# A change to a kernel

A Trainium2 kernel in raw Bass. Each change is traced through the code before it is run; then its result is given, and at the end why.

## The inputs

From the reference program:

~~~python
D_MODEL = 1024
BATCH = 1
SEQ = 256
DEPTH = 2
CHUNK = 64
PLE_DIM = 256
RMS_EPS = 1e-6
LRU_WIDTH = D_MODEL // 2
LRU_BLOCKS = 8
LRU_BLOCK = LRU_WIDTH // LRU_BLOCKS
CONV_WIDTH = 4
LRU_C = 8.0
ATT_HEADS = 8
ATT_HEAD_DIM = 64
ATT_WIDTH = ATT_HEADS * ATT_HEAD_DIM
IDX_HEADS = 8
IDX_DIM = 64
MAX_TOP_K = 256
Q_BLOCK = 128
N_BUCKETS = 32
MAX_DISTANCE = 128
EV_SPLIT = (LRU_WIDTH, LRU_WIDTH, ATT_WIDTH, ATT_WIDTH, ATT_WIDTH, IDX_HEADS * IDX_DIM, IDX_DIM, IDX_HEADS)
EV_IN = LRU_WIDTH * 2 + ATT_WIDTH * 3 + IDX_HEADS * IDX_DIM + IDX_DIM + IDX_HEADS
EV_OUT = LRU_WIDTH + ATT_WIDTH
RET_HEADS = 8
RET_QK_DIM = D_MODEL // RET_HEADS
RET_V_DIM = 2 * D_MODEL // RET_HEADS
RET_QK_WIDTH = RET_HEADS * RET_QK_DIM
RET_V_WIDTH = RET_HEADS * RET_V_DIM
OD_SPLIT = (RET_QK_WIDTH, RET_QK_WIDTH, RET_V_WIDTH, RET_V_WIDTH)
OD_IN = 2 * RET_QK_WIDTH + 2 * RET_V_WIDTH
ROPE_BASE = 10000.0
GN_EPS = 1e-5
N_GROUPS = 4
EXPERTS_PER_GROUP = 8
TOP_K_EXPERTS = 2
~~~

The reference program's inputs, by name, type and shape:

~~~text
x: float32 [1, 256, 1024]
p: float32 [2, 1, 256, 256]
rel_bias: float32 [32, 8]
mix_norm_g: float32 [2, 1024]
ffn_norm_g: float32 [2, 1024]
ple_norm_g: float32 [2, 1024]
ev_w_in: float32 [1, 1024, 3144]
ev_conv_w: float32 [1, 4, 512]
ev_conv_b: float32 [1, 512]
ev_lru_wa: float32 [1, 8, 64, 64]
ev_lru_ba: float32 [1, 512]
ev_lru_wx: float32 [1, 8, 64, 64]
ev_lru_bx: float32 [1, 512]
ev_lru_lambda: float32 [1, 512]
ev_q_norm_g: float32 [1, 64]
ev_k_norm_g: float32 [1, 64]
ev_w_out: float32 [1, 1024, 1024]
od_w_in: float32 [1, 1024, 6144]
od_gn_g: float32 [1, 2048]
od_w_out: float32 [1, 2048, 1024]
moe_w_group: float32 [2, 1024, 4]
moe_w_expert: float32 [2, 1024, 32]
moe_w_gate: float32 [2, 32, 1024, 512]
moe_w_up: float32 [2, 32, 1024, 512]
moe_w_down: float32 [2, 32, 512, 1024]
ple_w_up: float32 [2, 256, 1024]
ple_w_gate: float32 [2, 1024, 1024]
~~~

## The kernel

This version passes the check below. Parts that the changes do not touch are left out, as marked.

~~~python
from contextlib import ExitStack
import concourse.bass as bass
from concourse import mybir
ALU = mybir.AluOpType
ACT = mybir.ActivationFunctionType
F32 = mybir.dt.float32
I32 = mybir.dt.int32
BF16 = mybir.dt.bfloat16
AX = mybir.AxisListType.X
ds = bass.ds
P = 128
D = 1024
KD = D // P
S = 256
NT = S // P
BLK = 512
SLOT = KD * BLK
RING = 6
NSLOT = 10
DEPTH = 3
SPARE = RING
EARLY = 4
TAIL = NSLOT * SLOT + 2336
NH = 8
HD = 64
CH = 64
TOPK = 64
TOP = 2
NE = 32
LAST = NE - 1
NG = 4
EPG = NE // NG
FF = 512
KF = FF // P
PAIRS = 2 * S
TOK = 32
UNITS = S // TOK
QUARTERS = 4
QD = D // QUARTERS
VD = 256
EPS = 1e-6
GN_EPS = 1e-5
GELU_C = 0.7978845608028654
BANKS = 8
VECS = 82
KEPT = 4 * P + PAIRS + 2 * NE + EPG + NH + VECS
REL0 = S - 1
MASK = -1.0e30
TAKEN = -3.0e38
OUTSIDE = -1.0e38
class Loads:
    def __init__(self):
        even = [("iq", 0), ("q", 1), ("xa", 2), ("k", 3), ("ga", 4), ("v", 5), ("out0", 0), ("out1", 1)]
        odd = [("gate0_0", 7), ("gate0_1", 9), ("rq0", 0), ("rq1", 1), ("rk0", 2), ("rk1", 3), ("rv0", 4), ("rv1", 5),
               ("rv2", 0), ("rv3", 1), ("rg0", 2), ("rg1", 3), ("rg2", 4), ("rg3", 5)]
        odd += [(f"rout{c}", c) for c in range(4)]
        self.plain = [even, odd, [("gate1_0", 7), ("gate1_1", 2)]]
        self.at, self.turn, used = {}, {}, [0] * (NSLOT + 1)
        for name, slot in sum(self.plain, [("up0", NSLOT), ("up1", NSLOT)]):
            used[slot] += not name.startswith("gate")
            self.at[name], self.turn[name] = slot, used[slot]
GATE, UP, DOWN = range(3)
AHEAD = (GATE, DEPTH)
LENT = (UP, DEPTH)
EXPERT_SLOTS = [[[2, 3, 4], [5, 9, 8], [0, 7, 1]], [[4, 5, 9], [8, 0, 1], [7, 2, 3]]]
def ring_turn(kind, e):
    return e % DEPTH if kind != GATE or e < DEPTH else (e - 1) % DEPTH
def earlier(l, kind, j):
    apart = DEPTH if kind == GATE else LAST
    return l * sum(ring_turn(kind, e) == j for e in range(NE) if e != apart)
ROTATED = ("rq0", "rq1", "rk0", "rk1")
PRODUCTS = "a", "c", "b", "d", "a2", "b2", "c2"
HALF = KD // 2
SEVEN = ("rk0", "rk1", "rv0", "rv1", "rv2", "rv3")
LAST_BANKS = {"last_b": "yT3_0", "last_d": "yT3_1", "last_c": "gain1"}
GATE_LAG, BACK_LAG = 2, 4
HEAD_STEPS = NH + BACK_LAG
# ... lines 78 to 82 left out
    after = lambda l: [f"{w}{l}_{t}{i}" for t in range(2) for w in ("hT", "gate") for i in range(2)]
# ... lines 84 to 117 left out
    bank, turn, used = {}, {}, [0] * BANKS
# ... lines 119 to 131 left out
        bank[name], turn[name] = b, used[b]
    return bank, turn
def trunk(nc, x, ple_norm_g, ev_w_in, ev_w_out, od_w_in, od_w_out, moe_w_gate, moe_w_up, moe_w_down, ple_w_up,
          ple_w_gate, l_kept, l_bias, l_index, l_lru, l_route, l_p, c_rope, c_decay, out):
    loads = Loads()
    JOBS = pe_jobs()
    assert len(set(JOBS)) == len(JOBS)
    BANK, TURN = banks_of(JOBS)
    bias_scratch = nc.dram_tensor("bias_scratch", (NH, BLK), F32).ap()
    bias_copies = nc.dram_tensor("bias_copies", (P, NH * BLK), F32).ap()
    with ExitStack() as ctx:
        def sb(name, shape, dt=F32):
            return ctx.enter_context(nc.sbuf_tensor(name, shape, dt))
        def sem(name):
            return ctx.enter_context(nc.semaphore(name))
# ... lines 147 to 155 left out
        ident, before, ones, headmean = (cmain[:, i * P:(i + 1) * P] for i in range(4))
# ... lines 157 to 181 left out
        ps = ctx.enter_context(nc.psum_tensor("ps", [P, BANKS, 512], F32))
        def view(off, *dims, base=arena):
            n = 1
            for d in dims:
                n *= d
            assert base is not arena or off + n <= 18720, off + n
            v = base[:, off:off + n]
            names = "abcd"[:len(dims)]
            if len(dims) == 1:
                return v
            return v.rearrange(f"p ({' '.join(names)}) -> p {' '.join(names)}", **dict(zip(names, dims)))
        xT2 = xT[:, :, :].rearrange("p k s -> p (k s)")
        lent = h[:, :, :].rearrange("p t d -> p (t d)").rearrange("p (k n) -> p k n", k=KD // 2)
        def held(i, k, cols):
            return big[:, i * SLOT:i * SLOT + k * cols].rearrange("p (k n) -> p k n", k=k)
        def slot(name, k, cols):
            return held(loads.at[name], k, cols)
        R = 0
# ... lines 200 to 237 left out
        def out_quarters():
            return [held(loads.at[f"rout{2 + i}"], HALF, D)[:, :, BLK * j:BLK * j + BLK] for i in range(2) for j in range(2)]
# ... lines 240 to 261 left out
        shareT = view(o, S); o += 256
        yb = view(o, QD); o += 256
        landed = [sem(f"landed{i}") for i in range(NSLOT + 1)]
        weights_landed = [[sem(f"{w}_landed{j}") for w in ("gate", "up", "down")] for j in range(DEPTH)]
# ... lines 266 to 295 left out
        usq_ready, uroot_ready = sem("usq_ready"), sem("uroot_ready")
        ya_ready = sem("ya_ready")
        max_ready, exp_ready, probs_ready = sem("max_ready"), sem("exp_ready"), sem("probs_ready")
        h_ready = sem("h_ready")
        rlog_ready, rexp_ready = sem("rlog_ready"), sem("rexp_ready")
        assign_ready = sem("assign_ready")
        info_ready, rk_ready, wgt_ready = sem("info_ready"), sem("rk_ready"), sem("wgt_ready")
        dgain_ready = sem("dgain_ready")
        apart_ready, pick_begun, pick_ready = sem("apart_ready"), sem("pick_begun"), sem("pick_ready")
        first_pick = sem("first_pick")
        weigh_begun, share_ready = sem("weigh_begun"), sem("share_ready")
        picked_full, gu_full, share_full, y_full = (sem("picked_full"), sem("gu_full"), sem("share_full"), sem("y_full"))
        tanh_done, share_taken, y_taken = sem("tanh_done"), sem("share_taken"), sem("y_taken")
        xturn_done, xe_ready, gated_done, hid_done, hidT_ready = (sem("xturn_done"), sem("xe_ready"), sem("gated_done"),
                                                                  sem("hid_done"), sem("hidT_ready"))
        combined = sem("combined")
        ple_scaled = sem("ple_scaled")
        sig_ready, sig_used = sem("sig_ready"), sem("sig_used")
        rot_parts, rot_ready = sem("rot_parts"), sem("rot_ready")
        inner_ready = sem("inner_ready")
        out_sums_ready, out_tiles_ready, out_parts_used = sem("out_sums_ready"), sem("out_tiles_ready"), sem("out_parts_used")
        sums_ready, tiles_ready, values_ready = sem("sums_ready"), sem("tiles_ready"), sem("values_ready")
        gn_ready, gn_root = sem("gn_ready"), sem("gn_root")
        gtanh_ready, gtanh_used, ret_y_ready = sem("gtanh_ready"), sem("gtanh_used"), sem("ret_y_ready")
        ro_ready = sem("ro_ready")
        def bank(name):
            return ps[:, BANK[name], :]
        def full(eng, name):
            eng.wait_ge(bank_full[BANK[name]], TURN[name])
        def emptied(name, ins):
            ins.then_inc(bank_free[BANK[name]], 1)
        def taken(eng, name):
            eng.wait_ge(bank_free[BANK[name]], TURN[name])
        def units(l, e):
            return UNITS * (NE * l + 1) + e * UNITS
        def pick_units(l, e):
            return UNITS * (NE + 1) * l + e * UNITS
        def done(l, e):
            return UNITS * NE * l + e * UNITS
        class Steps:
            def __init__(self, eng, sem):
                self.eng, self.sem, self.n = eng, sem, 0
            def __call__(self, ins):
                self.n += 1
                ins.then_inc(self.sem, 1)
            def sync(self):
                self.eng.wait_ge(self.sem, self.n)
        def bc(ap, axis, shape):
            return ap.unsqueeze(axis).to_broadcast(shape)
        even = ev_w_in[0].rearrange("(k p) n -> p k n", p=P)
        oddw = od_w_in[0].rearrange("(k p) n -> p k n", p=P)
        COL = {"xa": 0, "ga": 512, "q": 1024, "k": 1536, "v": 2048, "iq": 2560}
# ... lines 348 to 350 left out
        RELEASE = {"iq": "iq1", "q": "q1", "xa": "xa1", "k": "k1", "ga": "ga1", "v": "v1", "out1": "out_11",
# ... lines 352 to 356 left out
        def product_of(m, t):
            return rkraw[:, t, :] if m < 2 else rv[:, t, (m - 2) * 512:(m - 1) * 512]
        def quarters(m):
            w = held(loads.at[SEVEN[m]], KD, BLK)
            return [w[:, HALF * i:HALF * i + HALF, VD * j:VD * j + VD] for i in range(2) for j in range(2)]
        BLOCK_READ = {"out0": 1, "rout0": 2, "rout1": 3}
        block = ctx.enter_context(nc.Block())
        @block.sync
        def _(sync):
# ... lines 366 to 383 left out
            def read_by(name):
                if name in BLOCK_READ:
                    sync.wait_ge(block_read, BLOCK_READ[name])
                else:
                    full(sync, RELEASE[name])
            def expert_read(l, kind, e):
                sync.wait_ge(y_full if kind == DOWN else gu_full, units(l, e) + UNITS)
            def slot_free(i):
                if i in holder:
                    how, *what = holder[i]
                    how(*what)
            def plain(name):
                i = loads.at[name]
                slot_free(i)
                dst, src = source(name)
                if name.startswith("gate"):
                    for n in range(2):
                        sync.dma_start(dst[:, 2 * n:2 * n + 2, :], src[:, 2 * n:2 * n + 2, :]).then_inc(
                            gate_piece_landed[2 * int(name[6]) + n], 16)
                else:
                    sync.dma_start(dst, src).then_inc(landed[i], 16)
                holder[i] = read_by, name
            def expert(l, kind, e, j):
                w = (eg, eu, ed)[kind][l]
                dst = held(EXPERT_SLOTS[l][j][kind], *((KF, D) if kind == DOWN else (KD, BLK)))
                sync.dma_start(dst.unsqueeze(1), w[:, ds(e, 1), :, :]).then_inc(weights_landed[j][kind], 16)
            def last_halves(l, kind):
                k = (KF if kind == DOWN else KD) // 2
                dst = held(EXPERT_SLOTS[l][LAST % DEPTH][kind], *((KF, D) if kind == DOWN else (KD, BLK)))
                for i in range(2):
                    sync.dma_start(dst[:, i * k:(i + 1) * k, :], (eg, eu, ed)[kind][l][:, LAST, i * k:(i + 1) * k, :]).then_inc(
                        half_landed[kind - 1][i], 16)
            def arena_free(l):
                if l:
                    full(sync, "yT3_1")
                else:
                    taken(sync, "logit1_3")
# ... lines 421 to 437 left out
            for l in range(2):
# ... lines 439 to 459 left out
                sync.dma_start(held(SPARE, KD, BLK), eg[l][:, AHEAD[1], :, :]).then_inc(spare_landed, 16)
                sync.wait_ge(h_seeded, QUARTERS * (l + 1))
                sync.dma_start(lent, eu[l][:, LENT[1], 0:KD // 2, :]).then_inc(lent_landed, 16)
                full(sync, f"up{l}_11")
# ... lines 464 to 495 left out
        def _(pe):
            next_job = [0]
            def begin(name):
                j = next_job[0]
                assert JOBS[j] == name, (JOBS[j], name)
                next_job[0] += 1
                if TURN[name] > 1:
                    pe.wait_ge(bank_free[BANK[name]], TURN[name] - 1)
                return bank(name)
            def end(name, ins):
                ins.then_inc(bank_full[BANK[name]], 1)
            def arrived(name):
                pe.wait_ge(landed[loads.at[name]], 16 * loads.turn[name])
                return name
            def transposes(name, sources, base=0):
                b = begin(name)
                for i, src in enumerate(sources):
                    ins = nc.tensor.transpose(b[:, i * P:(i + 1) * P], src, ident)
                end(name, ins)
            def features(names, w, rhs):
                for half, name in enumerate(names):
                    b = begin(name)
                    for i in range(2):
                        m = 2 * half + i
                        for k in range(KD):
                            ins = nc.tensor.matmul(b[:, i * S:(i + 1) * S], w[:, k, m * P:(m + 1) * P], rhs[:, k, :],
                                                   start=k == 0, stop=k == KD - 1)
                    end(name, ins)
            def tokens(names, w, first=0):
                for t, name in enumerate(names, first):
                    b = begin(name)
                    for k in range(KD):
                        ins = nc.tensor.matmul(b, xT[:, k, t * P:(t + 1) * P], w[:, k, :], start=k == 0,
                                               stop=k == KD - 1)
                    end(name, ins)
            def rows(name, lhs, blocks, kper, tiles=range(NT)):
                part = held_rows(name, tiles, kper)
                for i, blk in enumerate(blocks):
                    part(lhs, blk, i * kper, kper * len(blocks))
            def held_rows(name, tiles=range(NT), kper=4, ended=True):
                banks = {}
                def part(lhs, blk, k0, kt):
                    pieces = blk.startswith("gate")
                    w = slot(blk if pieces else arrived(blk), kper, D)
                    for t in tiles:
                        jobs = [f"{name}_{t}{half}" for half in range(2)]
                        turns = [(half, kk) for half in range(2) for kk in range(kper)]
                        if pieces and k0 == 0:
                            turns = [(half, kk) for kk in range(kper) for half in range(2)]
                        for half, kk in turns:
                            job, k = jobs[half], k0 + kk
                            if k == 0:
                                banks[job] = begin(job)
                            if pieces and half == 0 and kk % 2 == 0:
                                pe.wait_ge(gate_piece_landed[k // 2], 16 * (int(blk[4]) + 1))
                            ins = nc.tensor.matmul(banks[job], lhs(k, t), w[:, kk, half * 512:(half + 1) * 512],
                                                   start=k == 0, stop=k == kt - 1)
                            if k == kt - 1 and ended:
                                end(job, ins)
                    if blk in BLOCK_READ:
                        ins.then_inc(block_read, 1)
                return part
            def gain_rows(l):
                b = begin(f"gain{l}")
                pe.wait_ge(dgain_ready, l + 1)
                for q in range(QUARTERS):
                    ins = nc.tensor.matmul(b[TOK * q:TOK * q + TOK, 0:QD], ones[:, 0:TOK], dgain[:, 2 * q:2 * q + 2, :],
                                           start=True, stop=True)
                end(f"gain{l}", ins)
# ... lines 565 to 600 left out
            def head_means(names, srcs):
                for i, (name, src) in enumerate(zip(names, srcs)):
                    b = begin(name)
                    taken(pe, src)
                    end(name, nc.tensor.matmul(b, headmean, sq[:, i, :], start=True, stop=True))
# ... lines 606 to 656 left out
            def moe(l):
                def embed(t, half, k):
                    name = f"up{l}_{t}{half}"
                    w = slot(f"up{l}", 2, D)
                    ins = nc.tensor.matmul(bank(name) if k else begin(name), pT[:, l, k, t * P:(t + 1) * P],
                                           w[:, k, half * 512:(half + 1) * 512], start=k == 0, stop=k == 1)
                    if k:
                        end(name, ins)
                def turn_rows(t):
                    pe.wait_ge(xn_ready, NT * (2 * l + 1) + t + 1)
                    for c in range(2):
                        transposes(f"ffnT{l}_{t}{c}", [xn_t[:, t, k * P:(k + 1) * P] for k in range(4 * c, 4 * c + 4)])
                def route(t):
                    for c in range(2):
                        taken(pe, f"ffnT{l}_{t}{c}")
                    b = begin(f"route{l}_{t}")
                    for k in range(KD):
                        ins = nc.tensor.matmul(b[:, 0:NG + NE], xT[:, k, t * P:(t + 1) * P], wroute[:, l, k, :],
                                               start=k == 0, stop=k == KD - 1)
                    end(f"route{l}_{t}", ins)
                def settled(b):
                    pe.wait_ge(bank_free[b], max(TURN[j] for j in JOBS[:next_job[0]] if BANK[j] == b))
# ... lines 679 to 696 left out
                A = assign[:, 2].rearrange("p t g e -> p t (g e)")
# ... lines 698 to 702 left out
                end(f"count{l}", nc.tensor.matmul(b[:, 96:96 + NE], before, A[:, 1, :], start=False, stop=True))
                def gather(ready, by):
                    if ready is not None:
                        pe.wait_ge(pick_ready, ready)
                    for t in range(NT):
                        for q in range(QUARTERS):
                            ins = nc.tensor.matmul(ps[TOK * q:TOK * q + TOK, 4, 0:QD], pick[:, t, :],
                                                   xn_t[:, t, q * QD:(q + 1) * QD], start=t == 0, stop=t == NT - 1)
                    ins.then_inc(picked_full, by)
                def weights(kind, n, j, e=None):
                    if (kind, e) == AHEAD:
                        pe.wait_ge(spare_landed, 16 * (l + 1))
                        return held(SPARE, KD, BLK)
                    if kind == GATE and e is None:
                        j = (j - 1) % DEPTH
                    elif e is not None:
                        n = n if kind != GATE or e < DEPTH else (e - 1) // DEPTH
                        j = ring_turn(kind, e)
                    if kind == GATE or e != LAST:
                        pe.wait_ge(weights_landed[j][kind], 16 * earlier(l, kind, j) + 16 + n * 16)
                    return held(EXPERT_SLOTS[l][j][kind], *((KF, D) if kind == DOWN else (KD, BLK)))
                def gate_up(nn, j, by, e=None):
                    w = [weights(kind, n, j, e).rearrange("p k (b h n) -> p k h b n", b=2, h=2)
                         for kind, n in ((GATE, nn[0]), (UP, nn[1]))]
# ... lines 727 to 730 left out
                    for k in range(KD):
                        if e == LAST and k % (KD // 2) == 0:
                            pe.wait_ge(half_landed[0][k // (KD // 2)], 16 * (l + 1))
                        for i in range(4):
                            ins = nc.tensor.matmul(ps[TOK * i:TOK * i + TOK, 5, 0:2 * P].rearrange("p (b n) -> p b n", b=2),
                                                   xe[:, k, :], (low if k < KD // 2 else w)[i // 2][:, k, i % 2],
                                                   start=k == 0, stop=k == KD - 1)
                    ins.then_inc(gu_full, by)
                def turn_share(by):
                    for t in range(NT):
                        for q in range(QUARTERS):
                            ins = nc.tensor.matmul(ps[TOK * q:TOK * q + TOK, 6, t * P:(t + 1) * P], share[:, t, :], ident,
                                                   start=True, stop=True)
                    ins.then_inc(share_full, by)
                def down(nn, j, by, peeled=None):
                    if peeled == 0:
                        taken(pe, f"up{l}_11")
                    wd = weights(DOWN, nn[1], j, peeled)
                    for k in range(KF):
                        if peeled == LAST and k % (KF // 2) == 0:
                            pe.wait_ge(half_landed[1][k // (KF // 2)], 16 * (l + 1))
                        for q in range(QUARTERS):
                            ins = nc.tensor.matmul(ps[TOK * q:TOK * q + TOK, 7, 0:QD], hidT[:, k, :],
                                                   wd[:, k, q * QD:(q + 1) * QD], start=k == 0, stop=k == KF - 1)
                    ins.then_inc(y_full, by)
                def combine(by):
                    for t in range(NT):
                        for q in range(QUARTERS):
                            ins = nc.tensor.matmul(ps[:, q, t * QD:(t + 1) * QD], shareT[TOK * q:TOK * q + TOK, t * P:(t + 1) * P],
                                                   yb[TOK * q:TOK * q + TOK, :], start=False, stop=True,
                                                   skip_group_check=True)
                    ins.then_inc(combined, by)
                def step(e, n, j, peeled=None):
                    u, p = units(l, e), pick_units(l, e)
                    pe.wait_ge(xe_ready, u + UNITS)
                    gate_up(n, j, UNITS, peeled)
                    gather(p + 2 * UNITS, UNITS)
                    pe.wait_ge(share_ready, done(l, e) + UNITS)
                    turn_share(UNITS)
                    pe.wait_ge(hidT_ready, u + UNITS)
                    down(n, j, UNITS, peeled)
                    pe.wait_ge(share_taken, u + UNITS)
                    pe.wait_ge(y_taken, u + UNITS)
                    if peeled == 0:
                        pe.wait_ge(h_seeded, QUARTERS * (l + 1))
                    combine(UNITS)
                def chunks(e, n, j, peeled=None):
                    with pe.Fori(1, UNITS + 1) as c:
                        u = units(l, e)
                        gather(pick_units(l, e) + c, 1)
                        pe.wait_ge(xe_ready, u + c)
                        gate_up(n, j, 1, peeled)
                        pe.wait_ge(share_ready, done(l, e) + c)
                        turn_share(1)
                        pe.wait_ge(hidT_ready, u + c)
                        down(n, j, 1, peeled)
                        pe.wait_ge(share_taken, u + c)
                        pe.wait_ge(y_taken, u + c)
                        combine(1)
                def experts(one):
                    for e in range(EARLY):
                        one(e, (e // DEPTH, e // DEPTH), e % DEPTH, e)
                    with pe.Fori(0, (LAST - EARLY) // DEPTH) as it:
                        for j in range(DEPTH):
                            one(it * DEPTH + EARLY + j, (it + (EARLY - 1 + j) // DEPTH, it + (EARLY + j) // DEPTH),
                                (EARLY + j) % DEPTH)
                    one(LAST, (LAST // DEPTH, LAST // DEPTH), LAST % DEPTH, LAST)
                def after():
                    def turn_sums(t):
                        pe.wait_ge(h_ready, NT * (3 * l + 1) + t + 1)
                        for c in range(2):
                            transposes(f"hT{l}_{t}{c}", [h[:, t, k * P:(k + 1) * P] for k in range(4 * c, 4 * c + 4)])
                    turn_sums(0)
                    for t in range(NT):
                        for c in range(2):
                            taken(pe, f"hT{l}_{t}{c}")
                        part = held_rows(f"gate{l}", (t,))
                        for i in range(2):
                            part(lambda k, t: xT[:, k, t * P:(t + 1) * P], f"gate{l}_{i}", 4 * i, 8)
                            if (t, i) == (0, 0):
                                turn_sums(1)
                            if (l, t, i) == (0, 1, 0):
                                first_rows(0)
                embed(1, 1, 0)
                settled(4)
                pe.wait_ge(first_pick, l + 1)
                gather(None, UNITS)
                embed(1, 1, 1)
                for b in (5, 6):
                    settled(b)
                for q in range(1, QUARTERS):
                    begin(f"acc{l}_{q}")
                    pe.sem_inc(bank_full[BANK[f"acc{l}_{q}"]], 1)
                pe.wait_ge(info_ready, l + 1)
                count = pe.value_load(most[0:1, l:l + 1], min_val=0, max_val=S)
                at = next_job[0]
                pe.br_cond(count < TOK + 1, on_true=f"narrow{l}", on_false=f"wide{l}")
                with nc.body(f"narrow{l}", valid_engines=[pe.engine]):
                    experts(step)
                    onward = pe.mark_branch_hint_location()
                    after()
                    pe.br(f"combined{l}").branch_hint(onward)
                with nc.body(f"wide{l}", valid_engines=[pe.engine]):
                    next_job[0] = at
                    pe.wait_ge(h_seeded, QUARTERS * (l + 1))
                    experts(chunks)
                    after()
                    pe.br(f"combined{l}")
                nc.switch_bb(f"combined{l}")
            def first_rows(t):
                pe.wait_ge(xn_ready, NT * 2 + t + 1)
                for c in range(2):
                    transposes(f"mixT1_{t}{c}", [xn_t[:, t, k * P:(k + 1) * P] for k in range(4 * c, 4 * c + 4)])
            moe(0)
            for t in range(NT):
                for c in range(2):
                    taken(pe, f"mixT1_{t}{c}")
                for w in ROTATED[:2]:
                    tokens([f"{w}_{t}"], slot(arrived(w), KD, BLK), t)
                if t == 0:
                    first_rows(1)
            def turn_rotated(i):
                for t in range(NT):
                    n = 2 * i + t
                    pe.wait_ge(rot_ready, n + 1)
                    transposes(f"{ROTATED[i]}T_{t}", [rotd[:, n % 2, j * P:(j + 1) * P] for j in range(4)])
            def products(m):
# ... lines 858 to 862 left out
                for i in PRODUCTS:
# ... lines 864 to 868 left out
                    for k in range(HALF):
                        ins = nc.tensor.matmul(b, lhs[:, k, :], rhs[:, k, :], start=k == 0 and len(i) == 1, stop=k == HALF - 1,
                                               skip_group_check=True)
                    end(name, ins)
# ... lines 873 to 886 left out
            def out_block(c):
                for t in range(NT):
                    taken(pe, f"yT{c}_{t}")
                routs(lambda k, t: yT[k // 4][:, k % 4, t * P:(t + 1) * P], f"rout{c}", 4 * c, 8)
# ... lines 891 to 922 left out
            def out_product(job, lhs, rhs, fresh=True):
                b = begin(job) if fresh else bank(job)
                for k in range(HALF):
                    ins = nc.tensor.matmul(b, lhs[:, k, :], rhs[:, k, :], start=k == 0 and fresh, stop=k == HALF - 1,
                                           skip_group_check=True)
                end(job, ins)
# ... lines 929 to 943 left out
        def _(act):
            a = Steps(act, act_step)
            sc = nc.scalar
            def load(dst, src, s):
                act.dma_start(dst, src).then_inc(s, 16)
            load(kept[:, :], l_kept, const_loaded)
            load(view(R + 3072, NH + BLK)[0:NE, :], l_bias, table_loaded)
            def norm(i, ready, tiles=range(NT)):
                for t in tiles:
                    act.wait_ge(*ready(t))
                    sc.activation(xn[:, t * D:(t + 1) * D], h[:, t, :], ACT.Square,
                                  accum_out=nrm[:, t:t + 1]).then_inc(sumsq_ready, 1)
            def copy_out(name, dst, src, scale=1.0):
                full(act, name)
                emptied(name, sc.activation(dst, src, ACT.Copy, scale=scale))
            def scaled_half(name, g, t):
                full(act, name)
                for i in range(4):
                    ins = sc.activation(xT[:, 4 + i, t * P:(t + 1) * P], bank(name)[:, i * P:(i + 1) * P], ACT.Identity,
                                        scale=g[:, 4 + i:5 + i])
                emptied(name, ins)
# ... lines 965 to 970 left out
            act.wait_ge(lamabs_ready, 1)
            sc.activation(sp[:, 1, :], sp[:, 0, :], ACT.Exp, scale=-1.0).then_inc(lamexp_ready, 1)
            for i in range(2):
                copy_out(f"iq{i}", iqT[:, 2 * i:2 * i + 2, :].rearrange("p m s -> p (m s)"), bank(f"iq{i}"))
# ... lines 975 to 981 left out
            def raw_and_square(name, which, i):
                full(act, name)
                a(sc.activation(qkT[:, which, 2 * i:2 * i + 2, :].rearrange("p m s -> p (m s)"), bank(name), ACT.Copy))
                emptied(name, sc.activation(sq[:, i, :], bank(name), ACT.Square))
# ... lines 986 to 997 left out
            def roots(first):
                for i in range(2):
                    act.wait_ge(qms_ready, first + i + 1)
                    sc.activation(rsq[:, i, :], rsq[:, i, :], ACT.Sqrt).then_inc(qstd_ready, 1)
            roots(0)
            act.wait_ge(pads_zero, 1)
# ... lines 1004 to 1021 left out
            act.wait_ge(gelu_in, 1)
            sc.activation(gsq, gsq, ACT.Tanh, scale=GELU_C).then_inc(gelu_tanh, 1)
            act.wait_ge(bias_stored, 16)
            act.wait_ge(z_ready, 1)
            a(sc.activation(aa, thr, ACT.Exp, scale=-1.0))
            sc.activation(tz, thr, ACT.Tanh).then_inc(az_ready, 1)
            act.wait_ge(usq_ready, 1)
            sc.activation(tz, tz, ACT.Sqrt).then_inc(uroot_ready, 1)
            for t in range(NT):
                copy_out(f"v{t}", v_t[:, t, :], bank(f"v{t}"))
# ... lines 1032 to 1045 left out
            def mixed(t):
                scaled_half(f"mixT1_{t}1", gmix[:, 1, :], t)
            def moe(l):
                norm(2 * l + 1, lambda t: (h_ready, NT * 3 * l + t + 1))
                for t in range(NT):
                    name = f"ffnT{l}_{t}1"
                    full(act, name)
                    for i in range(4):
                        ins = sc.activation(xT[:, 4 + i, t * P:(t + 1) * P], bank(name)[:, i * P:(i + 1) * P],
                                            ACT.Identity, scale=gffn[:, l, 4 + i:5 + i])
                    emptied(name, ins)
                def embedded(t, half):
                    name = f"up{l}_{t}{half}"
                    full(act, name)
                    a(sc.activation(raw[:, t, half * 512:(half + 1) * 512], bank(name), ACT.Copy))
                    emptied(name, sc.activation(bank(name), bank(name), ACT.Square,
                                                accum_out=nrm[:, 4 + 2 * t + half:5 + 2 * t + half]))
                def seed(q):
                    sc.activation(ps[:, q, :].rearrange("p (t n) -> p t n", t=NT), h[:, :, q * QD:(q + 1) * QD],
                                  ACT.Copy).then_inc(h_seeded, 1)
                full(act, f"route{l}_1")
                for q, half in ((1, "00"), (3, "01"), (2, "10")):
# ... lines 1068 to 1072 left out
                act.wait_ge(rlog_ready, l + 1)
                sc.activation(ex, ex, ACT.Exp).then_inc(rexp_ready, 1)
                embedded(1, 1)
                act.wait_ge(info_ready, l + 1)
                def tanh(value, by):
                    act.wait_ge(gu_full, value)
                    sc.activation(th[0:2 * TOK].rearrange("p b n -> p (b n)"), ps[0:2 * TOK, 5, 0:2 * P], ACT.Tanh,
                                  scale=0.5).then_inc(tanh_done, by)
                def take_share(value, by):
                    act.wait_ge(share_full, value)
                    sc.activation(shareT, ps[:, 6, 0:S], ACT.Copy).then_inc(share_taken, by)
                def take_y(value, by):
                    act.wait_ge(y_full, value)
                    sc.activation(yb, ps[:, 7, 0:QD], ACT.Copy).then_inc(y_taken, by)
                count = act.value_load(most[0:1, l:l + 1], min_val=0, max_val=S)
                with act.If(count < TOK + 1):
                    with act.Fori(0, NE) as e:
                        for take in (tanh, take_share, take_y):
                            take(units(l, e) + UNITS, UNITS)
                with act.Else():
                    with act.Fori(0, NE) as e:
                        with act.Fori(1, UNITS + 1) as c:
                            for take in (tanh, take_share, take_y):
                                take(units(l, e) + c, 1)
                for n in range(4):
                    if n < NT:
                        t = n
                        copy_out(f"hT{l}_{t}1", xT[:, 4:8, t * P:(t + 1) * P], bank(f"hT{l}_{t}1").rearrange(
                            "p (m s) -> p m s", m=4))
                    name = f"gate{l}_{n // 2}{n % 2}"
                    if n >= 2:
                        act.wait_ge(sig_used, 4 * l + n - 1)
                    full(act, name)
                    emptied(name, sc.activation(sig[:, n % 2, :], bank(name), ACT.Tanh, scale=0.5))
                    if n == 1 and l == 0:
                        norm(2, lambda t: (h_ready, NT * 2 + t + 1), (0,))
                        mixed(0)
            moe(0)
            norm(2, lambda t: (h_ready, NT * 2 + t + 1), (1,))
            mixed(1)
            def turned_out(j):
                i, c = divmod(j, 2)
                for t in range(NT):
                    name = f"{ROTATED[j]}T_{t}"
                    copy_out(name, rkT[:, i, 4 * c:4 * c + 4, t * P:(t + 1) * P],
                             bank(name).rearrange("p (h s) -> p h s", h=4))
# ... lines 1119 to 1130 left out
            for n in range(8):
# ... lines 1132 to 1134 left out
                full(act, name)
                sc.activation(rota[:, n % 2, 0, :], bank(name), ACT.Tanh, scale=0.5).then_inc(gtanh_ready, 1)
            for i, dst in (("a", OP1), ("b", OP5), ("c", OP7)):
                copy_out(f"last_{i}", dst, bank(f"last_{i}"))
            moe(1)
        @block.vector
        def _(dve):
            v = Steps(dve, dve_step)
            ve = nc.vector
            def normalise(i, t):
                dve.wait_ge(sumsq_ready, NT * i + t + 1)
                ve.tensor_scalar(nrm[:, 2 + t:3 + t], nrm[:, t:t + 1], 1.0 / D, EPS, ALU.mult,
                                 ALU.add).then_inc(ms_ready, 1)
                dve.wait_ge(rstd_ready, NT * i + t + 1)
                ve.tensor_scalar(xn[:, t * D:(t + 1) * D], h[:, t, :], nrm[:, 2 + t:3 + t], None,
                                 ALU.mult).then_inc(xn_ready, 1)
            def scaled_half(name, g, t):
                full(dve, name)
                emptied(name, ve.tensor_tensor(xT[:, 0:4, t * P:(t + 1) * P], bank(name).rearrange("p (m s) -> p m s", m=4),
                                               bc(g[:, 0:4], 2, [P, 4, P]), ALU.mult))
            def add_rows(name, norm=None):
                for t in range(NT):
                    for half in range(2):
                        job = f"{name}_{t}{half}"
                        hh = h[:, t, half * 512:(half + 1) * 512]
                        full(dve, job)
                        emptied(job, ve.tensor_tensor(hh, hh, bank(job), ALU.add))
                        taken(dve, job)
                    dve.sem_inc(h_ready, 1)
                    if t == 0 and norm is not None:
                        normalise(norm, 0)
# ... lines 1166 to 1294 left out
            for t in range(NT):
# ... lines 1296 to 1309 left out
                v.sync()
                ve.tensor_scalar(soft[:, 0, t, :], soft[:, 0, t, :], -1.0, None, ALU.mult).then_inc(max_ready, 1)
            for t in range(NT):
                keys = (t + 1) * P
# ... lines 1314 to 1318 left out
            def gain_diagonals(l):
                ve.tensor_tensor(dgain, bc(ident, 1, [P, KD, P]), bc(gffn[:, l, :], 2, [P, KD, P]),
                                 ALU.mult).then_inc(dgain_ready, 1)
                full(dve, f"gain{l}")
                emptied(f"gain{l}", ve.transpose(gT, bank(f"gain{l}")[:, 0:QD].rearrange("p (m k) -> p k m", k=KD)))
            gain_diagonals(0)
            add_rows("out", 1)
            def mixed(t):
                scaled_half(f"mixT1_{t}0", gmix[:, 1, :], t)
            def moe(l):
                def turned(t):
                    name = f"ffnT{l}_{t}0"
                    full(dve, name)
                    emptied(name, ve.tensor_tensor(xT[:, 0:4, t * P:(t + 1) * P],
                                                   bank(name).rearrange("p (m s) -> p m s", m=4),
                                                   bc(gffn[:, l, 0:4], 2, [P, 4, P]), ALU.mult))
# ... lines 1335 to 1369 left out
                v.sync()
                ve.tensor_scalar(chosen, rest, TAKEN, None, ALU.is_equal).then_inc(assign_ready, 1)
                v(ve.tensor_tensor(ex[:, :, 0:NG], grp, bc(best, 2, [P, NT, NG]), ALU.subtract))
                v(ve.tensor_tensor(ex[:, :, NG:NG + 1], top[:, :, 1:2], top[:, :, 0:1], ALU.subtract))
# ... lines 1374 to 1388 left out
                def weighed():
# ... lines 1390 to 1402 left out
                    ins.then_inc(wgt_ready, 1)
                def turn_picked(value, pick_value, turn, by):
                    dve.wait_ge(picked_full, pick_value)
                    ve.transpose(xe, ps[:, 4, 0:QD].rearrange("p (m k) -> p k m", k=KD)).then_inc(xturn_done, by)
                    dve.wait_ge(xturn_done, turn)
                    ve.tensor_tensor(xe, xe, gT, ALU.mult).then_inc(xe_ready, by)
                def hidden(value, by):
                    t2, u2 = th[0:2 * TOK].rearrange("p b n -> p (b n)"), ps[0:2 * TOK, 5, 0:2 * P]
                    dve.wait_ge(tanh_done, value)
                    ve.scalar_tensor_tensor(out=t2, in0=t2, scalar=1.0, in1=u2, op0=ALU.add,
                                            op1=ALU.mult).then_inc(gated_done, by)
                    dve.wait_ge(gated_done, value)
                    for b in range(2):
                        ins = ve.scalar_tensor_tensor(
                            out=hid[2 * TOK * b:2 * TOK * b + 2 * TOK].rearrange("p m k -> p (m k)"), in0=th[0:2 * TOK, b, :],
                            scalar=0.5, in1=ps[2 * TOK:P, 5, b * P:(b + 1) * P], op0=ALU.mult, op1=ALU.mult)
                    ins.then_inc(hid_done, by)
                    dve.wait_ge(hid_done, value)
                    ve.transpose(hidT, hid.rearrange("p m k -> p k m")).then_inc(hidT_ready, by)
                def turn_narrow(e):
                    turn_picked(units(l, e) + UNITS, pick_units(l, e) + UNITS, done(l, e) + UNITS, UNITS)
                def hidden_narrow(e):
                    hidden(units(l, e) + UNITS, UNITS)
# ... lines 1426 to 1453 left out
                        turn_narrow(e + 1)
                    hidden_narrow(NE - 1)
                with dve.Else():
                    v.n = at
                    weighed()
                    with dve.Fori(0, EARLY) as e:
                        with dve.Fori(1, UNITS + 1) as c:
                            turn_picked(units(l, e) + c, pick_units(l, e) + UNITS + c, done(l, e) + c, 1)
                            hidden(units(l, e) + c, 1)
                    scaled()
                    with dve.Fori(EARLY, NE) as e:
                        with dve.Fori(1, UNITS + 1) as c:
                            turn_picked(units(l, e) + c, pick_units(l, e) + UNITS + c, done(l, e) + c, 1)
                            hidden(units(l, e) + c, 1)
                for t in range(NT):
                    hq = h[:, t, :].rearrange("p (q n) -> p q n", q=QUARTERS)
                    dve.wait_ge(combined, UNITS * NE * (l + 1))
                    ve.tensor_copy(hq, ps[:, 0:QUARTERS, t * QD:(t + 1) * QD]).then_inc(h_ready, 1)
                    if t == 1:
                        dve.wait_ge(h_ready, NT * (3 * l + 2))
                        for q in range(QUARTERS):
                            dve.sem_inc(bank_free[BANK[f"acc{l}_{q}"]], 1)
                    full(dve, f"hT{l}_{t}0")
                    emptied(f"hT{l}_{t}0", ve.tensor_copy(xT[:, 0:4, t * P:(t + 1) * P],
                                                          bank(f"hT{l}_{t}0").rearrange("p (m s) -> p m s", m=4)))
                for n in range(4):
                    t, half = divmod(n, 2)
                    cols = slice(half * 512, (half + 1) * 512)
                    taken(dve, f"gate{l}_{t}{half}")
                    ve.scalar_tensor_tensor(out=sigp[:, n % 2, :], in0=sig[:, n % 2, :], scalar=1.0,
                                            in1=ple[:, t, cols], op0=ALU.add, op1=ALU.mult).then_inc(sig_used, 1)
                    dve.wait_ge(sig_used, 4 * l + n + 1)
                    ins = ve.scalar_tensor_tensor(out=h[:, t, cols], in0=sigp[:, n % 2, :], scalar=0.5, in1=h[:, t, cols],
                                                  op0=ALU.mult, op1=ALU.add)
                    if l == 1:
# ... lines 1489 to 1491 left out
                    if half == 1:
                        v.sync()
                        dve.sem_inc(h_ready, 1)
                        normalise(2, t)
                        mixed(t)
            moe(0)
            def token_sums():
                ve.tensor_tensor(S1, A21, A22, ALU.add).then_inc(sums_ready, 1)
                ve.tensor_tensor(S3, A11, A21, ALU.subtract).then_inc(sums_ready, 1)
                dve.wait_ge(sums_ready, 2)
                ve.tensor_tensor(S2, S1, A11, ALU.subtract).then_inc(sums_ready, 1)
                dve.wait_ge(sums_ready, 3)
                ve.tensor_tensor(S4, A12, S2, ALU.subtract).then_inc(sums_ready, 1)
            def third_tile(m):
                dve.wait_ge(landed[loads.at[SEVEN[m]]], 16 * loads.turn[SEVEN[m]])
                B11, B12, B21, B22 = quarters(m)
                ve.tensor_tensor(T3, B22, B12, ALU.subtract).then_inc(tiles_ready, 1)
            def first_tile(m):
                B11, B12, B21, B22 = quarters(m)
                ve.tensor_tensor(B12, B12, B11, ALU.subtract).then_inc(tiles_ready, 1)
            def second_tile(m):
                B11, T1, B21, B22 = quarters(m)
                dve.wait_ge(tiles_ready, 4 * m + 2)
                ve.tensor_tensor(T2, B22, T1, ALU.subtract).then_inc(tiles_ready, 1)
            def fourth_tile(m):
                B11, T1, B21, B22 = quarters(m)
                dve.wait_ge(tiles_ready, 4 * m + 3)
                ve.tensor_tensor(T4, B21, T2, ALU.subtract).then_inc(tiles_ready, 1)
            dve.wait_ge(odd_loaded, 32)
            def rotate(n, source, done):
                t = n % 2
                if n >= 2:
                    dve.wait_ge(rot_ready, n - 1)
                src = source.rearrange("p (h a d) -> p h a d", h=4, a=2)
                pb = rota[:, n % 2, 1, :].rearrange("p (h a d) -> p h a d", h=4, a=2)
                cs, sn = (rope[:, t, j, :] for j in range(2))
                v(ve.tensor_tensor(rota[:, n % 2, 0, :].rearrange("p (h d) -> p h d", h=4),
                                   source.rearrange("p (h d) -> p h d", h=4), bc(cs, 1, [P, 4, P]), ALU.mult))
                v(ve.tensor_tensor(pb[:, :, 0, :], src[:, :, 1, :], bc(sn[:, 0:64], 1, [P, 4, 64]), ALU.mult))
                done(ve.tensor_tensor(pb[:, :, 1, :], src[:, :, 0, :], bc(sn[:, 64:128], 1, [P, 4, 64]), ALU.mult))
# ... lines 1532 to 1574 left out
            def odd_back(c, t):
                name = f"yT{c}_{t}"
                full(dve, name)
                emptied(name, ve.tensor_tensor(yT[c][:, :, t * P:(t + 1) * P],
                                               bank(name).rearrange("p (k s) -> p k s", k=4),
                                               bc(ggn[:, 4 * c:4 * c + 4], 2, [P, 4, P]), ALU.mult))
# ... lines 1581 to 1677 left out
        def _(pool):
# ... lines 1679 to 1683 left out
            def root(i):
                for t in range(NT):
                    pool.wait_ge(ms_ready, NT * i + t + 1)
                    po.tensor_tensor(nrm[:, 2 + t:3 + t], nrm[:, 2 + t:3 + t], neghalf[:, 0:1],
                                     ALU.pow).then_inc(rstd_ready, 1)
# ... lines 1689 to 1695 left out
            def moe(l):
                root(2 * l + 1)
                def pick_rows(e, columns, turn, by):
                    po.tensor_tensor(apart, bc(columns, 1, [P, NT, TOK]),
                                     rk[:, 0, :, ds(e, 1)].to_broadcast([P, NT, TOK]),
                                     ALU.subtract).then_inc(apart_ready, by)
                    pool.wait_ge(apart_ready, turn)
                    pool.sem_inc(pick_begun, 1)
                    po.tensor_scalar(pick, apart, 0.0, None, ALU.is_equal).then_inc(pick_ready, by)
                def weigh(e, turn, by):
                    pool.wait_ge(pick_ready, turn)
                    pool.sem_inc(weigh_begun, 1)
                    po.tensor_tensor(share, pick, rk[:, 1, :, ds(e, 1)].to_broadcast([P, NT, TOK]), ALU.mult).then_inc(share_ready, by)
                def rstd():
                    pool.wait_ge(ple_ms_ready, l + 1)
                    po.tensor_tensor(nrm[:, 2:4], nrm[:, 2:4], neghalf[:, 0:2], ALU.pow).then_inc(ple_rstd_ready, 1)
# ... lines 1712 to 1718 left out
                    def picked_and_weighed(e):
                        pool.wait_ge(picked_full, pick_units(l, e))
                        pick_rows(e, iota[:, 1:1 + TOK], done(l, e) + UNITS, UNITS)
                        pool.wait_ge(share_full, units(l, e))
                        weigh(e, pick_units(l, e) + UNITS, UNITS)
# ... lines 1724 to 1730 left out
                    def picked_and_weighed(e, c):
                        pool.wait_ge(picked_full, pick_units(l, e) + UNITS + c - 1)
                        pick_rows(e, iota[:, ds(c * TOK - (TOK - 1), TOK)], done(l, e) + c, 1)
                        pool.wait_ge(share_full, units(l, e) + c - 1)
                        weigh(e, pick_units(l, e) + c, 1)
# ... lines 1736 to 1745 left out
            root(2)
            pool.wait_ge(h_ready, NT * 3)
            pool.dma_start(decay, c_decay).then_inc(odd_loaded, 16)
            pool.dma_start(rope, c_rope).then_inc(odd_loaded, 16)
# ... lines 1750 to 1760 left out
_INS = ["x", "ple_norm_g", "ev_w_in", "ev_w_out", "od_w_in", "od_w_out", "moe_w_gate", "moe_w_up", "moe_w_down",
# ... lines 1762 to 1817 left out
def kernel(**inputs):
    import concourse.bacc as _bacc
    from concourse.bass_utils import run_bass_kernel_spmd as _run
    nc = _bacc.Bacc("TRN2", target_bir_lowering=False, num_devices=1)
    arrays, args = {}, []
    for name, a in _laid_out(inputs).items():
        arrays[f"in_{name}_dram"] = a
        args.append(nc.dram_tensor(f"in_{name}_dram", a.shape, mybir.dt.from_np(a.dtype), kind="ExternalInput").ap())
    args.append(nc.dram_tensor("out_dram", (1, S, D), F32, kind="ExternalOutput").ap())
    trunk(nc, *args)
    r = _run(nc, [arrays], core_ids=[0])
    return r.results[0]["out_dram"]
~~~

## The check

Each version is built for the chip and then run in the instruction-level simulator with its race detector on. The run must end, and the outputs must be finite and agree with the reference within bounds. A version can fail by a data race, a semaphore race, a deadlock, NaN or inf, wrong values, a read of memory that it has not written, or a refusal by the build. The simulator fills memory that was never written with NaN and refuses most reads of bytes that still belong to an earlier tile. The race detector takes semaphore waits and drains, with what follows from them, as order. Queue order serves between TensorE's matmuls and transposes, except in the row-tile case below; on another engine it does not order a compute instruction's write after an earlier compute instruction's read, whatever the distance. It also counts as data races, when nothing orders them, two engines on one PSUM bank and 32-partition quadrant, reads included; two matmuls from different row tiles of one tiling mode into one bank and quadrant; and two Pool instructions in which different Q7 cores both read or both write the same 16 partitions, the cores being counted from each operand's start partition. A wait on an engine's compute instruction covers its earlier compute instructions. Most reads of SBUF or PSUM bytes last written under another tensor's name are refused, padding included.

## Change 1, to the kernel above

~~~diff
--- before.py
+++ after.py
@@ -309,6 +309,7 @@
         xturn_done, xe_ready, gated_done, hid_done, hidT_ready = (sem("xturn_done"), sem("xe_ready"), sem("gated_done"),
                                                                   sem("hid_done"), sem("hidT_ready"))
         combined = sem("combined")
+        sum_left, sum_right = sem("sum_left"), sem("sum_right")
         ple_scaled = sem("ple_scaled")
         sig_ready, sig_used = sem("sig_ready"), sem("sig_used")
         rot_parts, rot_ready = sem("rot_parts"), sem("rot_ready")
@@ -797,15 +798,14 @@
                     one(LAST, (LAST // DEPTH, LAST // DEPTH), LAST % DEPTH, LAST)
                 def after():
                     def turn_sums(t):
-                        pe.wait_ge(h_ready, NT * (3 * l + 1) + t + 1)
                         for c in range(2):
+                            pe.wait_ge((sum_left, sum_right)[c], NT * l + t + 1)
                             transposes(f"hT{l}_{t}{c}", [h[:, t, k * P:(k + 1) * P] for k in range(4 * c, 4 * c + 4)])
                     turn_sums(0)
                     for t in range(NT):
-                        for c in range(2):
-                            taken(pe, f"hT{l}_{t}{c}")
                         part = held_rows(f"gate{l}", (t,))
                         for i in range(2):
+                            taken(pe, f"hT{l}_{t}{i}")
                             part(lambda k, t: xT[:, k, t * P:(t + 1) * P], f"gate{l}_{i}", 4 * i, 8)
                             if (t, i) == (0, 0):
                                 turn_sums(1)
@@ -1094,6 +1094,10 @@
                         with act.Fori(1, UNITS + 1) as c:
                             for take in (tanh, take_share, take_y):
                                 take(units(l, e) + c, 1)
+                for t in range(NT):
+                    act.wait_ge(combined, UNITS * NE * (l + 1))
+                    sc.activation(h[:, t, BLK:D].rearrange("p (q n) -> p q n", q=2), ps[:, 2:4, t * QD:(t + 1) * QD],
+                                  ACT.Copy).then_inc(sum_right, 1)
                 for n in range(4):
                     if n < NT:
                         t = n
@@ -1466,11 +1470,13 @@
                             turn_picked(units(l, e) + c, pick_units(l, e) + UNITS + c, done(l, e) + c, 1)
                             hidden(units(l, e) + c, 1)
                 for t in range(NT):
-                    hq = h[:, t, :].rearrange("p (q n) -> p q n", q=QUARTERS)
                     dve.wait_ge(combined, UNITS * NE * (l + 1))
-                    ve.tensor_copy(hq, ps[:, 0:QUARTERS, t * QD:(t + 1) * QD]).then_inc(h_ready, 1)
+                    ve.tensor_copy(h[:, t, 0:BLK].rearrange("p (q n) -> p q n", q=2),
+                                   ps[:, 0:2, t * QD:(t + 1) * QD]).then_inc(sum_left, 1)
+                    for summed in (sum_left, sum_right):
+                        dve.wait_ge(summed, NT * l + t + 1)
+                    dve.sem_inc(h_ready, 1)
                     if t == 1:
-                        dve.wait_ge(h_ready, NT * (3 * l + 2))
                         for q in range(QUARTERS):
                             dve.sem_inc(bank_free[BANK[f"acc{l}_{q}"]], 1)
                     full(dve, f"hT{l}_{t}0")
~~~

### Trace

1. The hunks, in order.
- Hunk 1 adds the semaphores `sum_left` and `sum_right`.
- Hunk 2 (PE `after`): `turn_sums` waits on `sum_left` or `sum_right` per half, in place of `h_ready`. `taken(pe, hT{l}_{t}{i})` moves into the `i` loop. It touches `h`, `xT`, the `hT` and `gate` banks and `bank_free`.
- Hunk 3 (ACT): two new copies, `ps[:, 2:4, t*256:(t+1)*256]` into `h[:, t, 512:1024]`, behind `combined`, each incrementing `sum_right`.
- Hunk 4 (DVE): the copy shrinks to banks 0:2 into `h[:, t, 0:512]` and increments `sum_left`. DVE then waits on both sums and does `sem_inc(h_ready, 1)`. The wait `h_ready >= NT*(3l+2)` is removed.

2. Counts. Each new semaphore has one producer and gains 2 per layer. PE and DVE wait for `NT*l+t+1`: 1, 2 in layer 0 and 3, 4 in layer 1. `combined` is awaited at 8*32*(l+1) = 256 and 512, the value DVE already uses. ACT's new loop lies after the If/Else, so both branches reach it. PE traces `after()` twice but runs one body. The values match.

3. Operands. The ACT source is [128, 2, 256] fp32 in PSUM, and the destination is 512 columns rearranged with q=2, also [128, 2, 256]. `combine` writes `ps[:, q, t*QD:(t+1)*QD]`, so quarter q holds columns 256q onward. Banks 2 and 3 give columns 512..1023, banks 0 and 1 give 0..511. ScalarE may read PSUM and write SBUF. Shapes and columns agree.

4. Do two engines meet on an accumulator bank? DVE reads banks 0 and 1, ACT reads 2 and 3, both after `combined` covers every combining matmul. Before the change PE's `turn_sums(0)` could already start after the t=0 copy while DVE still read banks 0..3 for t=1. The `hT{l}_0c` jobs are therefore either outside banks 0..3 or held by `begin` until the `acc` release. The second case would have blocked only until t=1, but DVE waits `full(dve, hT{l}_00)` at t=0 before that release, so `hT_00` lies outside. The release now follows `dve.wait_ge(summed, NT*l+2)` for both sums, so every reader of banks 0..3 has completed first. The removed `h_ready` wait is replaced by these two.

5. The bank table and job order (`banks_of`, `pe_jobs`) are left out. The order of `begin` calls is unchanged by the diff.

6. Cycle of waits? ACT's two new copies wait only on `combined`. DVE at t=0: copy, `sum_left`>=1, `sum_right`>=1, `full(hT_00)`. PE's `hT_00` needs `sum_left`>=1 and its bank, `hT_01` needs `sum_right`>=1. PE then takes `hT_00`, emptied by DVE, and runs gate part 0. `turn_sums(1)` needs both sums at 2. DVE's t=1 copy follows its `hT_00` copy, which has been issued. PE then takes `hT_01`, emptied by ACT's `copy_out` at n=0. If a `gate` or `hT_1c` job needs an `acc` bank, DVE's t=1 release depends only on `hT_00` and ACT's copies. If `hT_10` reuses the bank of `hT_01`, `begin` waits on ACT's `copy_out`, which needs only `hT_01` full. No cycle forms.

7. The moved `taken`. Part i=0 has k0=0 and reads `xT[:, 0..3, t]`, which DVE's copy of `hT_t0` writes. Part i=1 reads k=4..7, which ACT's `copy_out` of `hT_t1` writes. Each read sits behind its own `taken`. For t=1, `first_rows(0)` comes after part 0 as before. Later writes of `xT` tile 0 by `mixed(0)` follow `mixT1_0c`, PE jobs issued after tile 0's gate matmuls, so the full wait covers them.

8. PE reads of `h`. Job c=0 reads k=0..3 (columns 0..511) behind `sum_left`. Job c=1 reads 512..1023 behind `sum_right`. Both are covered by the engine-attached increments.

9. The new writer of `h`: who touched those bytes before? `h` is seeded into PSUM by ACT's `seed(q)`, then lent: `sync.dma_start(lent, eu[l][:, LENT[1], ...])` after `h_seeded`. PE's `gate_up` for expert 3 reads it, on an earlier PE instruction than the last `combine`. `act.wait_ge(combined, ...)` covers those reads, and through PE's wait for the load (in the omitted part of `gate_up`) the DMA write. ACT's own earlier reads of `h` (`norm`, `seed`) need more than queue order. `seed` increments `h_seeded`; PE waits `h_seeded >= QUARTERS*(l+1)` in `step` (peeled 0) and at the head of the wide body, before `combine`. So seed, PE, `combined`, ACT copy is a semaphore chain, and the wait covers the earlier `norm` too. DVE's `normalise` reads of `h` increment `xn_ready`, which PE's `turn_rows` awaits earlier. All are ordered.

10. Later users of `h`. DVE's `scalar_tensor_tensor(out=h[:, t, cols], ..., in1=h[:, t, cols])` reads ACT's half; DVE has waited `sum_right` to `NT*l+2`. It overwrites bytes PE's transposes read: `taken(dve, gate{l}_{t}{half})` follows gate matmuls issued after those transposes. The name is `h` for both writers.

11. `h_ready` as a semaphore. DVE's total is unchanged: layer 0 gives 2 from `add_rows`, 3 and 4 here, 5 and 6 in the gate loop. The Trainium skill, PSUM — Partial Sum Buffer, warns that a sequencer increment is no completion signal. Here it follows completion waits on both copies, so it is sound. Is an increment unordered with a wait? Values 3 and 4 (9, 10) now have no waiter. ACT's wait for 2 in `norm(2l+1)` precedes, through `seed` and `combined`, increment 3. The waits for 5 and 6 (`norm(2)`, Pool's `h_ready >= 6`) count DVE increments, all now from DVE's sequencer in program order, so each value has one possible source. Earlier, the removed wait also ordered the engine-attached increments before the later `sem_inc`; with none left in this loop, that role lapses.

12. ACT neighbours. Before the new copies stands `take_y` (bank 7 into `yb`); after them `copy_out` of `hT_01` into `xT`. The two copies write different tiles of `h` and read bank 2:4 on one engine. No shared bytes. Later users of banks 2 and 3 start from the `bank_free` release of step 4.

13. `bank_free` semaphores. PE can now start part 0 before ACT has emptied `hT_01`. Could `taken(pe, hT_01)` be met by another increment? Any later job on that bank passes `begin`, which waits for `TURN-1`, so the increments on one bank stay in sequence. The `acc` releases come from DVE after ACT's copies; on banks 0..3 no other job is open then.

14. Forecast. No race, cycle or wrong index follows from the printed lines. The riskiest new access is ACT's write of `h[:, t, 512:1024]` from banks 2 and 3. It is closed in front by `act.wait_ge(combined, UNITS * NE * (l + 1))` and behind by `dve.wait_ge(summed, NT * l + t + 1)` ahead of the bank release. The version is expected to pass, with the omitted bank table as the residual doubt.

Verdict before the run: it passes the check (chance of passing: 85 in 100).

### Result

The version passed the check. It also gave the right result on a Trainium2 chip.

## Why change 1 passed

A near version failed with a data race:

~~~text
PsumBankConflict: PSUM bank conflict (core 0): DVE READ(ps) and the earlier PE WRITE(ps) both use PSUM bank 0, partitions 0-31, and nothing orders them: the earlier instruction is PE instruction #2678 and engine DVE is only synchronized with PE instructions through #2677.
Prior Instruction I-1565 :  PE Matmult out=[dt.float32@ps_set+256:[[4096, 128], [1, 256]]] in=[dt.float32@big_set+42240:[[43296, 32], [1, 256]], dt.float32@big_set+42112:[[43296, 32], [1, 128]]] start_tensor_calc=False stop_tensor_calc=True tile_size=(32, 128) tile_position=(0, 0) 
[cut]
~~~

From that version to this one (the hunks that bear on the fault; 3 others are left out):

~~~diff
--- before.py
+++ after.py
@@ -755,8 +755,6 @@
                                                    wd[:, k, q * QD:(q + 1) * QD], start=k == 0, stop=k == KF - 1)
                     ins.then_inc(y_full, by)
-                def combine(by, peeled=None):
+                def combine(by):
                     for t in range(NT):
-                        if t and peeled == LAST:
-                            ins.then_inc(tile_summed, 1)
                         for q in range(QUARTERS):
                             ins = nc.tensor.matmul(ps[:, q, t * QD:(t + 1) * QD], shareT[TOK * q:TOK * q + TOK, t * P:(t + 1) * P],
@@ -1100,8 +1096,5 @@
                                 take(units(l, e) + c, 1)
                 for t in range(NT):
-                    if t:
-                        act.wait_ge(combined, UNITS * NE * (l + 1))
-                    else:
-                        act.wait_ge(tile_summed, l + 1)
+                    act.wait_ge(combined, UNITS * NE * (l + 1))
                     sc.activation(h[:, t, BLK:D].rearrange("p (q n) -> p q n", q=2), ps[:, 2:4, t * QD:(t + 1) * QD],
                                   ACT.Copy).then_inc(sum_right, 1)
@@ -1478,8 +1471,5 @@
                             hidden(units(l, e) + c, 1)
                 for t in range(NT):
-                    if t:
-                        dve.wait_ge(combined, UNITS * NE * (l + 1))
-                    else:
-                        dve.wait_ge(tile_summed, l + 1)
+                    dve.wait_ge(combined, UNITS * NE * (l + 1))
                     ve.tensor_copy(h[:, t, 0:BLK].rearrange("p (q n) -> p q n", q=2),
                                    ps[:, 0:2, t * QD:(t + 1) * QD]).then_inc(sum_left, 1)
~~~

The change puts a second reader on the accumulator banks: DVE copies `ps[:, 0:2, t * QD:(t + 1) * QD]` and ACT copies `ps[:, 2:4, t * QD:(t + 1) * QD]`. In `combine`, both token tiles share each bank q, t=0 in columns 0..255 and t=1 in 256..511. So no copy may start before the t=1 matmuls into its banks are done. `dve.wait_ge(combined, UNITS * NE * (l + 1))` and its ACT twin keep that order for both tiles, since `combined` hangs on the last matmul.

The near version let the t=0 copies start on `tile_summed`, incremented after the four t=0 matmuls of the last expert. The message names a DVE read and a PE write on bank 0, partitions 0-31. The prior matmul writes `ps_set+256`, 256 columns, which fits q=0, t=1 of `combine`; it is #2678, and DVE is synchronized only through #2677. `tile_summed` hangs on the matmul just before it (t=0, q=3), so the DVE read is the t=0 copy of banks 0:2, which follows that wait.

The rule comes from the Trainium skill, PSUM — Partial Sum Buffer: two engines on one bank and quadrant collide even at disjoint columns, so guards go by bank. The message agrees. The near version on a chip: not run.

Behind the copies, `dve.wait_ge(summed, NT * l + t + 1)` holds the bank release until both readers finish.

The trace in hindsight. Step 4 decided it: readers on separate banks, "both after `combined` covers every combining matmul". Step 9 closed ACT's write of `h`.

Step 11's "all now from DVE's sequencer" concerns values 1 to 6, which the printed `dve.sem_inc(h_ready, 1)` lines give.

Steps 5, 6 and 13 rested on the left-out `banks_of` and `pe_jobs`, step 9 on the omitted wait in `gate_up`, step 11 on the left-out lines holding no other wait on `h_ready`. The pass, with a right result on a chip, settles the doubt about the bank table: no cycle and no conflict was met.

To carry over. When the evacuation of a PSUM accumulator is split between engines or started earlier, list the banks each copy reads and check that its wait covers the last matmul into those banks, including matmuls into other columns of the same bank.
